# A change to a kernel

A Trainium2 kernel in Tile for eight cores. Each change is traced through the code before it is run; then its result is given, and at the end why.

## The inputs

From the reference program:

~~~python
D_MODEL = 1024
BATCH = 1
SEQ = 1024
DEPTH = 1
ATT_HEAD_DIM = 64
ATT_HEADS = (D_MODEL // 2) // ATT_HEAD_DIM
ATT_W = ATT_HEADS * ATT_HEAD_DIM
IDX_HEADS = 4
IDX_DIM = 64
TOPK_MAX = 256
Q_BLOCK = 128
HG_KDIM = 128
HG_VDIM = 128
HG_HEADS = (D_MODEL // 2) // HG_VDIM
HG_W = HG_HEADS * HG_VDIM
HG_CHUNK = 64
MIX_W = ATT_W + HG_W
D_FF = 4 * D_MODEL
ROPE_THETA = 10000.0
ALPHA = (2.0 * DEPTH) ** 0.25
BETA = (8.0 * DEPTH) ** -0.25
LN_EPS = 1e-5
RMS_EPS = 1e-6
SPLIT_SIZES = (ATT_W, ATT_W, ATT_W,
               IDX_HEADS * IDX_DIM, IDX_DIM, IDX_HEADS,
               HG_HEADS * HG_KDIM, HG_HEADS * HG_KDIM,
               HG_W, HG_W)
N_IN_COLS = sum(SPLIT_SIZES)
kernel_name = "hymba_dsa_hgrn2_deepnorm"
_drawn_inputs = setup_float32
def setup_float32(seed: int = 0) -> dict:
    key = jax.random.key(0)
    ks = jax.random.split(key, 12)
    f32 = jnp.float32
    x = jax.random.normal(ks[0], (BATCH, SEQ, D_MODEL), f32)
    w_in = jax.random.normal(ks[1], (DEPTH, D_MODEL, N_IN_COLS), f32) * D_MODEL ** -0.5
    w_o = jax.random.normal(ks[2], (DEPTH, MIX_W, D_MODEL), f32) * (MIX_W ** -0.5 * BETA)
    lb_logits = jax.random.normal(ks[3], (DEPTH + 1, HG_HEADS, HG_KDIM), f32) * 0.5
    hg_norm_g = 1.0 + 0.02 * jax.random.normal(ks[4], (DEPTH, HG_HEADS, HG_VDIM), f32)
    ln1_g = 1.0 + 0.02 * jax.random.normal(ks[5], (DEPTH, D_MODEL), f32)
    ln1_b = 0.02 * jax.random.normal(ks[6], (DEPTH, D_MODEL), f32)
    w_up = jax.random.normal(ks[7], (DEPTH, D_MODEL, D_FF), f32) * D_MODEL ** -0.5
    w_down = jax.random.normal(ks[8], (DEPTH, D_FF, D_MODEL), f32) * (D_FF ** -0.5 * BETA)
    ln2_g = 1.0 + 0.02 * jax.random.normal(ks[9], (DEPTH, D_MODEL), f32)
    ln2_b = 0.02 * jax.random.normal(ks[10], (DEPTH, D_MODEL), f32)
    return {"x": x, "w_in": w_in, "w_o": w_o, "lb_logits": lb_logits, "hg_norm_g": hg_norm_g,
            "ln1_g": ln1_g, "ln1_b": ln1_b, "w_up": w_up, "w_down": w_down,
            "ln2_g": ln2_g, "ln2_b": ln2_b}
def setup_float32(seed=0):
    import zlib
    import numpy as np
    out = dict(_drawn_inputs(seed))
    spreads = {}
    factors = {}
    for name, (base, spread) in spreads.items():
        noise = np.random.default_rng([zlib.crc32(name.encode()), seed]).standard_normal(out[name].shape)
        drawn = base * np.exp(spread * noise) if base else spread * noise
        out[name] = __import__('jax').numpy.asarray(drawn.astype(out[name].dtype))
    for name, factor in factors.items():
        out[name] = (out[name] * factor).astype(out[name].dtype)
    return out
def setup_inputs():
    return {k: jnp.asarray(v).astype(jnp.bfloat16) for k, v in setup_float32(0).items()}
~~~

## The kernel

This version passes the check below. Lines that stand in the diff are not repeated here, as marked.

~~~python
import numpy as np
from ml_dtypes import bfloat16 as BFN
# ... lines 3 to 8 stand in the diff
AX = mybir.AxisListType
ET = mybir.EngineType
ALL = [list(range(8))]
K1, K2 = 7, 7
SB = float(2.0 ** 100)
W2 = 1.25
ALPHA = float(2.0 ** 0.25)
def input_shard_spec():
    return {"x": (None, ("core_a", "core_b", "hbm"), None)}
def _consts():
    pos = np.arange(1024, dtype=np.float32)
    inv = np.power(np.float32(10000.0), -np.arange(32, dtype=np.float32) / np.float32(32))
    ang = pos[:, None] * inv[None, :]
    cos, sin = np.cos(ang), np.sin(ang)
# ... lines 23 to 29 stand in the diff
    reset = np.ones((128, 512), np.float32)
    reset[:, ::32] = 0.0
    eye = np.eye(128, dtype=np.float32)
    a_hi = np.float32(BFN(ALPHA))
    a_lo = np.float32(ALPHA) - a_hi
    return tab, cm, eye.astype(BFN), np.concatenate([tri, reset, eye * a_hi, eye * a_lo], axis=1).astype(BFN)
def kernel(tc, ins, outs):
    nc = tc.nc
    V, A, P, T, S = nc.vector, nc.scalar, nc.gpsimd, nc.tensor, nc.sync
    tab_np, cm_np, id_np, misc_np = _consts()
    tab_d = nc.inline_tensor(tab_np, "tabc")
    cm_d = nc.inline_tensor(cm_np, "cmaskc")
    id_d = nc.inline_tensor(id_np, "identc")
    misc_d = nc.inline_tensor(misc_np, "miscc")
    w_in = ins["w_in"][0].rearrange("(k p) n -> p k n", p=128)
    w_o = ins["w_o"][0].rearrange("(k p) n -> p k n", p=128)
# ... lines 46 to 52 stand in the diff
            tc.manual_schedule(engines={ET.PE, ET.Activation, ET.DVE, ET.Pool, ET.SP}):
        def sync_dep(a, b, why):
            tc.add_manual_dep(a.ins, b.ins.name,
                              mybir.DependencyInfo(mybir.DependencyClass.Sync, mybir.DependencyReason.DATA), reason=why)
        def wload(name, tag, c0, n=512):
# ... lines 58 to 72 stand in the diff
        S.dma_start(out=sm8[8:16, :], in_=ins["ln1_g"][0].rearrange("(k p) -> k p", p=128))
        S.dma_start(out=sm8[16:24, :], in_=ins["ln1_b"][0].rearrange("(k p) -> k p", p=128))
        w_f, _ = wload("w_f", "u3", 2372)
        w_k, _ = wload("w_k", "u0", 512)
        cos, sin, mcol = tab[:, 0:32], tab[:, 32:64], tab[:, 64:72]
        ones = sp.tile([128, 1], BF, name="ones")
        P.memset(ones[:], 1.0)
        t0 = sp.tile([128, 2], F32, name="t0")
        P.memset(t0[:, 0:1], 0.5)
        P.memset(t0[:, 1:2], 0.0)
        epsr = sp.tile([128, 2], F32, name="epsr")
        P.memset(epsr[:, 0:1], 1e-6)
        P.memset(epsr[:, 1:2], 1e-5)
        kx = sp.tile([128, 4, 640], BF, name="kx")
        P.memset(kx[:], 0.0)
        om = sp.tile([128, 8], F32, name="om")
        P.tensor_scalar(out=om[:], in0=mcol, scalar1=-1.0, scalar2=1.0, op0=alu.mult, op1=alu.add)
        def transposes(t, src, n, o=0):
            for i in range(n):
# ... lines 92 to 97 stand in the diff
        V.tensor_copy(xT[:], xt_ps[:])
        def rope(eng, dst, src, nh, tmp1, tmp2):
            s4 = src.rearrange("p (h t d) -> p h t d", t=2, d=32)
            a4 = tmp1.rearrange("p (h t d) -> p h t d", t=2, d=32)
            b4 = tmp2.rearrange("p (h t d) -> p h t d", t=2, d=32)
            d4 = dst.rearrange("p (h t d) -> p h t d", t=2, d=32)
            c4 = cos.unsqueeze(1).unsqueeze(1).to_broadcast([128, nh, 2, 32])
            s3 = sin.unsqueeze(1).to_broadcast([128, nh, 32])
            eng.tensor_tensor(out=a4, in0=s4, in1=c4, op=alu.mult)
            eng.tensor_tensor(out=b4[:, :, 0, :], in0=s4[:, :, 1, :], in1=s3, op=alu.mult)
            eng.tensor_tensor(out=b4[:, :, 1, :], in0=s4[:, :, 0, :], in1=s3, op=alu.mult)
            eng.tensor_tensor(out=d4[:, :, 0, :], in0=a4[:, :, 0, :], in1=b4[:, :, 0, :], op=alu.subtract)
            eng.tensor_tensor(out=d4[:, :, 1, :], in0=a4[:, :, 1, :], in1=b4[:, :, 1, :], op=alu.add)
        def proj_rows(w, n=512):
            ps = pm.tile([128, 512], F32, name="mm")
            for k in range(8):
                T.matmul(ps[:, 0:n], xT[:, k, :], w[:, k, :], start=(k == 0), stop=(k == 7))
            return ps
        def proj_cols(w):
            ps = pm.tile([128, 512], F32, name="mm")
            for h in range(4):
                for k in range(8):
# ... lines 120 to 128 stand in the diff
        ixr = sp.tile([128, 384], BF, name="ixr")
        r1 = sp.tile([128, 320], F32, name="r1", tag="h1")
        r2 = sp.tile([128, 320], F32, name="r2", tag="h2")
        rope(V, ixr[:, 256:320], ix_ps[:, 256:320], 1, r1[:, 256:320], r2[:, 256:320])
        V.tensor_copy(ixr[:, 320:384], ixr[:, 256:320])
        it_ps = tps()
        T.transpose(it_ps[:, 2, :], ixr[:, 256:384], idb[:])
        ik_mine = sp.tile([128, 128], BF, name="ik_mine")
        V.tensor_copy(ik_mine[:], it_ps[:, 2, :])
        ik_all = sp.tile([128, 8, 128], BF, name="ik_all")
        allgather(ik_all[:], ik_mine[:])
        rope(V, ixr[:, 0:256], ix_ps[:, 0:256], 4, r1[:, 0:256], r2[:, 0:256])
        iw = sp.tile([128, 4], F32, name="iw")
        V.tensor_copy(iw[:], ix_ps[:, 320:324])
        iq_ps = tps()
        transposes(iq_ps, ixr, 2)
        iqT = sp.tile([128, 2, 128], BF, name="iqT")
        A.copy(iqT[:], iq_ps[:, 0:2, :])
        T.transpose(iq_ps[:, 4, 0:24], sm8[:], idb[0:24, 0:24])
        smT = sp.tile([128, 24], F32, name="smT")
        V.tensor_copy(smT[:], iq_ps[:, 4, 0:24])
        lb = sp.tile([128, 8], F32, name="lb")
        V.tensor_tensor(out=lb[:, 0:4], in0=smT[:, 4:8], in1=smT[:, 0:4], op=alu.subtract)
        A.activation(out=lb[:, 4:8], in_=lb[:, 0:4], func=AF.Exp)
# ... lines 153 to 159 stand in the diff
            hs = (h % 2) * 64
            for c in range(2):
                mm0 = T.matmul(lg[:, c * 512:(c + 1) * 512], iqT[hs:hs + 64, h // 2, :],
                               ik_all[hs:hs + 64, c * 4:(c + 1) * 4, :], start=True, stop=True)
                if h == 0 and c == 0:
# ... lines 165 to 176 stand in the diff
        w_v, _ = wload("w_v", "u1", 1024)
        w_hq, _ = wload("w_hq", "s0", 1860)
        w_q, _ = wload("w_q", "u2", 0)
        w_i, _ = wload("w_i", "s1", 2884)
        w_g, _ = wload("w_g", "s2", 3396)
        ng = sp.tile([128, 512], BF, name="ng")
        S.dma_start(out=ng[:], in_=ins["hg_norm_g"][0].rearrange("h v -> (h v)").partition_broadcast(128))
        wo_sb = wp.tile([128, 8, 1024], BF, name="wo_sb")
        ea = sp.tile([128, 512], F32, name="ea", tag="h1")
        A.activation(out=ea[:], in_=f_ps[:], func=AF.Relu, bias=40.0)
        A.activation(out=ea[:], in_=ea[:], func=AF.Exp, scale=-1.0, bias=40.0)
        l1 = sp.tile([128, 512], F32, name="l1", tag="h2")
        A.activation(out=l1[:], in_=ea[:], func=AF.Ln, bias=1.0)
        l2 = sp.tile([128, 512], F32, name="l2", tag="h3")
        for h in range(4):
            sl = slice(h * 128, (h + 1) * 128)
# ... lines 193 to 220 stand in the diff
        cc_ = sp.tile([128, 512], F32, name="cc_", tag="h3b")
        cmx = sp.tile([128, 512], F32, name="cmx", tag="cmx")
        ed = sp.tile([128, 512], F32, name="ed", tag="ed")
        dl = sp.tile([128, 260], F32, name="dl")
        dl_all = sp.tile([128, 8, 260], F32, name="dl_all")
        hv = sp.tile([128, 512], BF, name="hv")
        qd = sp.tile([128, 512], BF, name="qd")
        qb = sp.tile([128, 512], BF, name="qb")
        q_r = sp.tile([128, 512], BF, name="q_r", tag="kqr")
# ... lines 230 to 236 stand in the diff
            A.activation(out=cmx[:], in_=cmx[:], func=AF.Exp, scale=-1.0)
            A.activation(out=ed[:], in_=cc_[:], func=AF.Exp)
            kd4 = kx[:].rearrange("p h (b s) -> p h b s", s=160)[:, :, :, 0:32]
            P.tensor_tensor(out=kd4, in0=km[:].rearrange("p (h b t) -> p h b t", h=4, t=32),
                            in1=cmx[:].rearrange("p (h b t) -> p h b t", h=4, t=32), op=alu.mult)
            tb = cc_[:].rearrange("p (h b t) -> p h b t", h=4, t=32)[:, :, :, 31]
            rr = sp.tile([128, 4, 5], F32, name="rr")
            P.memset(rr[:, :, 0:1], 0.0)
            for b in range(4):
                P.tensor_tensor(out=rr[:, :, b + 1:b + 2], in0=rr[:, :, b:b + 1], in1=tb[:, :, b:b + 1], op=alu.add)
            ee = sp.tile([128, 4, 4, 4], F32, name="ee")
            P.tensor_tensor(out=ee[:], in0=rr[:, :, 1:5].unsqueeze(3).to_broadcast([128, 4, 4, 4]),
                            in1=rr[:, :, 0:4].unsqueeze(2).to_broadcast([128, 4, 4, 4]), op=alu.subtract)
            P.tensor_scalar(out=ee[:], in0=ee[:], scalar1=0.0, scalar2=None, op0=alu.min)
# ... lines 251 to 273 stand in the diff
            for i in range(1, 4):
                P.tensor_tensor(out=kx[:, :, i * 128:i * 128 + 32 * i].rearrange("p h (j t) -> p h j t", t=32), in0=kd4[:, :, 0:i, :],
                                in1=ee[:, :, i - 1, 0:i].unsqueeze(3).to_broadcast([128, 4, i, 32]), op=alu.mult)
            P.tensor_tensor(out=qb[:].rearrange("p (h b t) -> p h b t", h=4, t=32), in0=qd[:].rearrange("p (h b t) -> p h b t", h=4, t=32),
                            in1=e0[:].unsqueeze(3).to_broadcast([128, 4, 4, 32]), op=alu.mult)
            g_ps = proj_rows(w_g)
            gsb = sp.tile([128, 512], F32, name="gsb", tag="h1")
            gs = sp.tile([128, 512], F32, name="gs", tag="h3")
            A.copy(gsb[:], g_ps[:])
            A.activation(out=gs[:], in_=g_ps[:], func=AF.Relu, bias=40.0)
            A.activation(out=gs[:], in_=gs[:], func=AF.Exp, scale=-1.0, bias=40.0)
            A.activation(out=gs[:], in_=gs[:], func=AF.Ln, bias=1.0)
            A.activation(out=gs[:], in_=gs[:], func=AF.Exp, scale=-1.0)
            at_ps = pm.tile([128, 512], F32, name="mm")
            for h in range(4):
                for i in range(4):
                    c0 = h * 128 + i * 32
                    T.matmul(at_ps[:, c0:c0 + 32], kx[:, h, i * 128:(i + 1) * 128], qd[:, c0:c0 + 32], start=True, stop=True)
            hold["at"] = at_ps
            P.tensor_tensor(out=gs[:], in0=gs[:], in1=gsb[:], op=alu.mult)
            P.tensor_tensor(out=gn[:], in0=gs[:], in1=ng[:], op=alu.mult)
        def stage_mask():
            V.tensor_tensor(out=atm[:].rearrange("p (h t) -> p h t", h=4), in0=hold["at"][:].rearrange("p (h t) -> p h t", h=4),
                            in1=tri.unsqueeze(1).to_broadcast([128, 4, 128]), op=alu.mult)
        st = sp.tile([128, 8], F32, name="st")
        am = sp.tile([128, 1024], F32, name="am", tag="am")
        V.tensor_reduce(out=st[:, 0:1], in_=acc[:], axis=AX.X, op=alu.min)
        V.tensor_tensor_reduce(out=am[:], in0=acc[:], in1=cm[:], scale=1.0, scalar=-1e30, op0=alu.add, op1=alu.max, accum_out=st[:, 1:2])
        V.tensor_scalar(out=st[:, 2:3], in0=st[:, 1:2], scalar1=st[:, 0:1], scalar2=1e-18, op0=alu.subtract, op1=alu.max)
        V.tensor_scalar(out=st[:, 3:4], in0=st[:, 2:3], scalar1=1.0 + 2.0 ** -6, scalar2=None, op0=alu.mult)
# ... lines 304 to 322 stand in the diff
            return tcur
        t1 = bisect(t0[:, 0:1], 1.0, K1, 0)
        cen = sp.tile([128, 1], F32, name="cen")
        V.tensor_scalar(out=cen[:], in0=t1, scalar1=-(2.0 ** -10), scalar2=None, op0=alu.add)
        key = sp.tile([128, 1024], BF, name="key2", tag="key2")
# ... lines 328 to 339 stand in the diff
        gts = sp.tile([128, 1024], BF, name="gts", tag="acc")
        A.activation(out=gts[:], in_=gt[:], func=AF.Copy, scale=SB, bias=-SB)
        cum = sp.tile([128, 1024], F32, name="cum", tag="am")
        V.tensor_tensor_scan(out=cum[:], data0=ones[:].to_broadcast([128, 1024]), data1=eq[:], initial=0.0, op0=alu.mult, op1=alu.add)
# ... lines 344 to 351 stand in the diff
        wus, wds = [], []
        slots = [("s3", "u3"), ("u0", "u1"), ("u2", "s0"), ("s1", "s2")]
        def ffn_load(n):
            if n == 4:
                both = sp.tile([128, 8192], BF, name="wx", tag="kvall")
                wu = both[:, 0:4096].rearrange("p (k f) -> p k f", k=8)
                wd = both[:, 4096:8192].rearrange("p (k f) -> p k f", k=4)
            else:
                su, sd = slots[n if n < 4 else n - 5]
                wu = wp.tile([128, 8, 512], BF, name=f"wu{n}", tag=su)[:]
                wd = wp.tile([128, 4, 1024], BF, name=f"wd{n}", tag=sd)[:]
            S.dma_start(out=wu, in_=w_up[:, :, n * 512:(n + 1) * 512])
            S.dma_start(out=wd, in_=w_dn[:, n * 4:(n + 1) * 4])
            wus.append(wu)
            wds.append(wd)
# ... lines 367 to 373 stand in the diff
            P.tensor_tensor(out=dpr[:], in0=dpr[:], in1=om[:].unsqueeze(2).to_broadcast([128, 8, 4]), op=alu.add)
            wsc = sp.tile([128, 8, 4], F32, name="wsc")
            P.memset(wsc[:, 6, :], 1.0)
            for c in range(5, -1, -1):
                P.tensor_tensor(out=wsc[:, c, :], in0=wsc[:, c + 1, :], in1=dpr[:, c + 1, :], op=alu.mult)
            P.tensor_tensor(out=wsc[:, 0:7, :], in0=wsc[:, 0:7, :], in1=mcol[:, 0:7].unsqueeze(2).to_broadcast([128, 7, 4]), op=alu.mult)
            s_ps = pm.tile([128, 512], F32, name="mm")
            for c in range(7):
                uc = rp.tile([128, 512], BF, name="uc", tag="hr")
                P.tensor_tensor(out=uc[:].rearrange("p (h v) -> p h v", h=4), in0=dl_all[:, c, 0:256].bitcast(BF).rearrange("p (h v) -> p h v", h=4),
                                in1=wsc[:, c, :].unsqueeze(2).to_broadcast([128, 4, 128]), op=alu.mult)
                T.matmul(s_ps[:], idb[:], uc[:], start=(c == 0), stop=(c == 6))
            s_in = sp.tile([128, 512], BF, name="s_in")
            A.copy(s_in[:], s_ps[:])
            ho_ps = pm.tile([128, 512], F32, name="mm")
            for h in range(4):
                sl = slice(h * 128, (h + 1) * 128)
                T.matmul(ho_ps[:, sl], atm[:, sl], hv[:, sl], start=True, stop=False)
                T.matmul(ho_ps[:, sl], qb[:, sl], s_in[:, sl], start=False, stop=True)
            ms = sp.tile([128, 4], F32, name="ms")
            jk = sp.tile([128, 512], BF, name="jk", tag="kqr")
            for h in range(4):
                sl = slice(h * 128, (h + 1) * 128)
                A.activation(out=jk[:, sl], in_=ho_ps[:, sl], func=AF.Square, accum_out=ms[:, h:h + 1])
            A.activation(out=ms[:], in_=ms[:], func=AF.Ln, scale=1.0 / 128, bias=epsr[:, 0:1])
            A.activation(out=ms[:], in_=ms[:], func=AF.Exp, scale=-0.5)
            hraw = sp.tile([128, 512], F32, name="hraw", tag="h5")
            for h in range(4):
                sl = slice(h * 128, (h + 1) * 128)
                A.activation(out=hraw[:, sl], in_=ho_ps[:, sl], func=AF.Copy, scale=ms[:, h:h + 1])
            P.tensor_tensor(out=mix[:, 512:1024], in0=hraw[:], in1=gn[:], op=alu.mult)
        stage_state()
        o_ps = pm.tile([128, 512], F32, name="mm")
        nmx = sp.tile([128, 8], F32, name="nmx")
        smx = sp.tile([128, 8], F32, name="smx")
        rs = sp.tile([128, 8], F32, name="rs")
        pks, pts = {}, {}
        y_ps = None
        def qk(h):
            hs = (h % 2) * 64
            s_ = pb.tile([128, 1024], F32, name="big")
            for c in range(2):
                T.matmul(s_[:, c * 512:(c + 1) * 512], qT[hs:hs + 64, h // 2, :],
                         kv_all[hs:hs + 64, c * 4:(c + 1) * 4, (h // 2) * 128:(h // 2 + 1) * 128], start=True, stop=True)
# ... lines 418 to 424 stand in the diff
            tp = tps()
            transposes(tp, pks[h], 8)
            pT = rp.tile([128, 8, 128], BF, name="pT")
            if h % 2 == 0:
                V.tensor_copy(pT[:], tp[:])
            else:
                A.copy(pT[:], tp[:])
            pts[h] = pT
        def pv(h):
            for r in range(8):
                T.matmul(o_ps[:, h * 64:(h + 1) * 64], pts[h][:, r, :], kv_all[:, r, 512 + h * 64:512 + (h + 1) * 64],
                         start=(r == 0), stop=(r == 7))
            if h % 2:
                j = h // 2
                V.reciprocal(out=rs[:, h - 1:h + 1], in_=smx[:, h - 1:h + 1])
                V.tensor_tensor(out=mix[:, j * 128:(j + 1) * 128].rearrange("p (h d) -> p h d", h=2),
                                in0=o_ps[:, j * 128:(j + 1) * 128].rearrange("p (h d) -> p h d", h=2),
                                in1=rs[:, h - 1:h + 1].unsqueeze(2).to_broadcast([128, 2, 64]), op=alu.mult)
        def ymm(lhsT, w2, start=False, stop=False):
            for c in range(2):
# ... lines 445 to 474 stand in the diff
                V.bn_stats(out=bst[:, c, :], in_=ps[:, c * 512:(c + 1) * 512])
            mv = rp.tile([128, 4], F32, name="mv")
            V.bn_aggr(out=mv[:, 0:2], in_=bst[:])
            V.tensor_scalar(out=mv[:, 3:4], in0=mv[:, 0:1], scalar1=-1.0, scalar2=None, op0=alu.mult)
            A.activation(out=mv[:, 2:3], in_=mv[:, 1:2], func=AF.Ln, bias=epsr[:, 1:2])
            A.activation(out=mv[:, 2:3], in_=mv[:, 2:3], func=AF.Exp, scale=-0.5)
# ... lines 481 to 510 stand in the diff
            h2 = rp.tile([128, 4, 128], BF, name="h2")
            V.tensor_tensor(out=h2[:], in0=hr[:], in1=hr[:], op=alu.mult)
            h2s[n] = h2
        def down(n):
            for f in range(4):
                for c in range(2):
                    T.matmul(d_ps[:, c * 512:(c + 1) * 512], h2s[n][:, f, :], wds[n][:, f, c * 512:(c + 1) * 512],
                             start=(n == 0 and f == 0), stop=(n == 7 and f == 3))
        up(0)
        for n in range(1, 8):
            up(n)
            down(n - 1)
            if n == 4:
                for a in (ahi, alo):
                    for c in range(2):
# ... lines 526 to 538 stand in the diff
~~~

## The check

Each version is built for the chip and then run in the instruction-level simulator with its race detector on. The run must end, and the outputs must be finite and agree with the reference within bounds. A version can fail by a data race, a semaphore race, a deadlock, NaN or inf, wrong values, a read of memory that it has not written, or a refusal by the build. The simulator fills memory that was never written with NaN and refuses most reads of bytes that still belong to an earlier tile. Tile gives a tile its slot at its first write; tiles of one tag take their slots in the order in which the code first writes them, while other ready work may be reordered; a deadlock over slots is found when the kernel is built.

## Change 1, to the kernel above

~~~diff
--- before.py
+++ after.py
@@ -3,6 +3,7 @@
 import concourse.bass as bass
 from concourse import mybir
 from concourse.alu_op_type import AluOpType as alu
+from concourse.dve_ops import TENSOR_ADD_SAT
 AF = mybir.ActivationFunctionType
 BF = mybir.dt.bfloat16
 F32 = mybir.dt.float32
@@ -23,7 +24,13 @@
     m = np.zeros((1024, 8), np.float32)
     for c in range(8):
         m[c * 128:(c + 1) * 128, :c] = 1.0
-    tab = np.concatenate([cos, sin, m], axis=1).astype(np.float32)
+    offs = []
+    for n, w in ((K1, 1.0), (K2, W2)):
+        for _ in range(n):
+            w = w / 2.0
+            offs += [-255.5, 0.5 * w, -0.5 * w]
+    offs = np.tile(np.array(offs, np.float32), (1024, 1))
+    tab = np.concatenate([cos, sin, m, offs], axis=1).astype(np.float32)
     idx = np.arange(1024, dtype=np.float32)
     cm = np.where(idx[None, :] <= pos[:, None], np.float32(0.0), np.float32(-1e18)).astype(BFN)
     tri = (np.arange(128)[:, None] <= np.arange(128)[None, :]).astype(np.float32)
@@ -46,7 +53,7 @@
     w_up = ins["w_up"][0].rearrange("(k p) n -> p k n", p=128)
     w_dn = ins["w_down"][0].rearrange("(k p) n -> p k n", p=128)
     with tc.sbuf_pool(name="wts", bufs=1) as wp, tc.sbuf_pool(name="act", bufs=1) as sp, \
-            tc.sbuf_pool(name="rot", bufs=2) as rp, \
+            tc.sbuf_pool(name="rot", bufs=2) as rp, tc.sbuf_pool(name="prb", bufs=3) as ap, \
             tc.tile_pool(name="psb", bufs=2, space=bass.MemoryType.PSUM) as pb, \
             tc.tile_pool(name="psm", bufs=2, space=bass.MemoryType.PSUM) as pm, \
             tc.tile_pool(name="pst", bufs=2, space=bass.MemoryType.PSUM) as pt, \
@@ -58,15 +65,15 @@
             wt = wp.tile([128, 8, n], BF, name=name, tag=tag)
             d = S.dma_start(out=wt[:], in_=w_in[:, :, c0:c0 + n])
             return wt, d
-        pid = S.partition_id()
         x_sb = sp.tile([128, 1024], BF, name="x_sb")
-        S.dma_start(out=x_sb[:], in_=ins["x"][0])
+        A.dma_start(out=x_sb[:], in_=ins["x"][0])
         idb = sp.tile([128, 128], BF, name="idb")
         A.dma_start(out=idb[:], in_=id_d[:, :])
         w_idx = wp.tile([128, 8, 324], BF, name="w_idx")
         A.dma_start(out=w_idx[:], in_=w_in[:, :, 1536:1860])
+        pid = S.partition_id()
         A.preload_act_table_set("natural_log_exp_and_others")
-        tab = sp.tile([128, 72], F32, name="tab")
+        tab = sp.tile([128, 72 + 3 * (K1 + K2)], F32, name="tab")
         S.dma_start(out=tab[:], in_=tab_d[bass.ds(pid * 128, 128), :])
         sm8 = sp.tile([24, 128], BF, name="sm8")
         S.dma_start(out=sm8[0:8, :], in_=ins["lb_logits"].rearrange("l h k -> (l h) k"))
@@ -92,6 +99,13 @@
                 T.transpose(t[:, o + i, :], src[:, i * 128:(i + 1) * 128], idb[:])
         def tps():
             return pt.tile([128, 8, 128], BF, name="tp")
+        warm = sp.tile([128, 512], BF, name="warm", tag="z0")
+        V.memset(warm[:], 0.0)
+        def warmup(n):
+            w_ps = pm.tile([128, 512], F32, name="mm")
+            for i in range(n):
+                T.matmul(w_ps[:], warm[:, 0:128], warm[:], start=(i == 0), stop=(i == n - 1))
+        warmup(6)
         xt_ps = tps()
         transposes(xt_ps, x_sb, 8)
         xT = sp.tile([128, 8, 128], BF, name="xT", tag="xT")
@@ -120,9 +134,11 @@
                     T.matmul(ps[:, h * 128:(h + 1) * 128], w[:, k, h * 128:(h + 1) * 128], xT[:, k, :],
                              start=(k == 0), stop=(k == 7))
             return ps
-        def allgather(dst, src):
-            with tc.collective(replica_groups=ALL, shared_outs=[dst], sems=1) as cc:
+        def allgather(dst, src, stream=None, before=None):
+            with tc.collective(replica_groups=ALL, shared_outs=[dst], sems=1, stream=stream) as cc:
                 (recv,) = cc.sems
+                if before:
+                    before()
                 inc = cc.remote_dma_broadcast_einops(dst, src, remote_sem=recv, repeat="R p f -> S p R f")
                 cc.wait_inc(recv, inc, acquire=[dst])
         ix_ps = proj_rows(w_idx, 324)
@@ -153,7 +169,11 @@
         V.tensor_scalar(out=lb[:, 4:8], in0=lb[:, 4:8], scalar1=1.0, scalar2=None, op0=alu.add)
         V.reciprocal(out=lb[:, 0:4], in_=lb[:, 4:8])
         V.tensor_scalar(out=lb[:, 4:8], in0=lb[:, 0:4], scalar1=-1.0, scalar2=1.0, op0=alu.mult, op1=alu.add)
-        f_ps = proj_cols(w_f)
+        f_ps = pm.tile([128, 512], F32, name="mm")
+        def f_proj(h, ks):
+            for k in ks:
+                T.matmul(f_ps[:, h * 128:(h + 1) * 128], w_f[:, k, h * 128:(h + 1) * 128], xT[:, k, :],
+                         start=(k == 0), stop=(k == 7))
         acc = sp.tile([128, 1024], F32, name="acc", tag="acc")
         for h in range(4):
             lg = pb.tile([128, 1024], F32, name="big")
@@ -165,12 +185,18 @@
                     cm = sp.tile([128, 1024], BF, name="cm", tag="cm")
                     d = S.dma_start(out=cm[:], in_=cm_d[bass.ds(pid * 128, 128), :])
                     sync_dep(d, mm0, "indexer gather first")
-            rl = rp.tile([128, 1024], F32, name="rl", tag="rl")
-            A.activation(out=rl[:], in_=lg[:], func=AF.Relu)
             if h == 0:
-                V.tensor_scalar(out=acc[:], in0=rl[:], scalar1=iw[:, 0:1], scalar2=None, op0=alu.mult)
+                V.tensor_scalar(out=acc[:], in0=lg[:], scalar1=0.0, scalar2=iw[:, 0:1], op0=alu.max, op1=alu.mult)
             else:
+                rl = rp.tile([128, 1024], F32, name="rl", tag="rl")
+                A.activation(out=rl[:], in_=lg[:], func=AF.Relu)
                 V.scalar_tensor_tensor(out=acc[:], in0=rl[:], scalar=iw[:, h:h + 1], in1=acc[:], op0=alu.mult, op1=alu.add)
+            if h == 1:
+                f_proj(0, range(0, 4))
+            if h == 2:
+                f_proj(0, range(4, 8))
+        for h in range(1, 4):
+            f_proj(h, range(8))
         misc = sp.tile([128, 896], BF, name="misc")
         S.dma_start(out=misc[:], in_=misc_d[:, :])
         tri, reset, ahi, alo = misc[:, 0:128], misc[:, 128:640], misc[:, 640:768], misc[:, 768:896]
@@ -193,28 +219,35 @@
             A.activation(out=l2[:, sl], in_=ea[:, sl], func=AF.Ln, scale=lb[:, h:h + 1], bias=1.0)
         P.tensor_tensor(out=l2[:], in0=l2[:], in1=l1[:], op=alu.subtract)
         kv_mine = sp.tile([128, 1024], BF, name="kv_mine")
-        k_ps = proj_rows(w_k)
-        k_sb = sp.tile([128, 512], F32, name="k_sb", tag="ksb")
-        A.copy(k_sb[:], k_ps[:])
+        hold = {}
         km = sp.tile([128, 512], F32, name="km")
-        A.activation(out=km[:], in_=l1[:], func=AF.Exp, scale=-1.0)
-        v_ps = proj_rows(w_v)
-        A.copy(kv_mine[:, 512:1024], v_ps[:])
         q1 = sp.tile([128, 512], F32, name="q1", tag="h4")
         q2 = sp.tile([128, 512], F32, name="q2", tag="h5")
-        k_r = sp.tile([128, 512], BF, name="k_r", tag="kqr")
-        rope(P, k_r[:], k_sb[:], 8, q1[:], q2[:])
-        P.tensor_scalar(out=km[:], in0=km[:], scalar1=-1.0, scalar2=1.0, op0=alu.mult, op1=alu.add)
-        hq_ps = proj_cols(w_hq)
-        hq = sp.tile([128, 512], F32, name="hq", tag="h1")
-        for h in range(4):
-            sl = slice(h * 128, (h + 1) * 128)
-            A.activation(out=hq[:, sl], in_=hq_ps[:, sl], func=AF.Copy, scale=lb[:, 4 + h:5 + h])
-        kt_ps = tps()
-        transposes(kt_ps, k_r, 4)
-        A.copy(kv_mine[:, 0:512].rearrange("p (a b) -> p a b", a=4), kt_ps[:, 0:4, :])
         kv_all = sp.tile([128, 8, 1024], BF, name="kv_all", tag="kvall")
-        allgather(kv_all[:], kv_mine[:])
+        def make_kv():
+            k_ps = proj_rows(w_k)
+            k_sb = sp.tile([128, 512], F32, name="k_sb", tag="ksb")
+            A.copy(k_sb[:], k_ps[:])
+            A.activation(out=km[:], in_=l1[:], func=AF.Exp, scale=-1.0)
+            v_ps = proj_rows(w_v)
+            A.copy(kv_mine[:, 512:1024], v_ps[:])
+            k_r = sp.tile([128, 512], BF, name="k_r", tag="kqr")
+            rope(P, k_r[:], k_sb[:], 8, q1[:], q2[:])
+            P.tensor_scalar(out=km[:], in0=km[:], scalar1=-1.0, scalar2=1.0, op0=alu.mult, op1=alu.add)
+            hq_ps = proj_cols(w_hq)
+            hold["hq"] = hq = sp.tile([128, 512], F32, name="hq", tag="h1")
+            for h in range(4):
+                sl = slice(h * 128, (h + 1) * 128)
+                A.activation(out=hq[:, sl], in_=hq_ps[:, sl], func=AF.Copy, scale=lb[:, 4 + h:5 + h])
+            kt_ps = tps()
+            transposes(kt_ps, k_r, 4)
+            A.copy(kv_mine[:, 0:512].rearrange("p (a b) -> p a b", a=4), kt_ps[:, 0:4, :])
+        allgather(kv_all[:], kv_mine[:], before=make_kv)
+        hq = hold["hq"]
+        seen = sp.tile([1, 16], BF, name="seen")
+        S.dma_start(out=seen[:, 0:8], in_=kv_all[0:1, 0, 0:8])
+        for k in range(0, 8, 4):
+            S.dma_start(out=wo_sb[:, k:k + 4], in_=w_o[:, k:k + 4])
         qp_ps = proj_rows(w_q)
         q_sb = sp.tile([128, 512], F32, name="q_sb", tag="ksb")
         A.copy(q_sb[:], qp_ps[:])
@@ -230,7 +263,6 @@
         qT = sp.tile([128, 4, 128], BF, name="qT")
         atm = sp.tile([128, 512], BF, name="atm")
         gn = sp.tile([128, 512], F32, name="gn", tag="h2")
-        hold = {}
         def stage_scan():
             V.tensor_tensor_scan(out=cc_[:], data0=reset, data1=l2[:], initial=0.0, op0=alu.mult, op1=alu.add)
             V.tensor_scalar(out=cmx[:], in0=cc_[:], scalar1=-80.0, scalar2=None, op0=alu.max)
@@ -251,23 +283,25 @@
             A.activation(out=ee[:], in_=ee[:], func=AF.Exp)
             e0 = sp.tile([128, 4, 4], F32, name="e0")
             A.activation(out=e0[:], in_=rr[:, :, 0:4], func=AF.Exp)
-            P.tensor_tensor(out=qd[:], in0=hq[:], in1=ed[:], op=alu.mult)
-            kf = sp.tile([128, 4, 4, 32], BF, name="kf")
-            P.tensor_tensor(out=kf[:], in0=kd4, in1=ee[:, :, 3, :].unsqueeze(3).to_broadcast([128, 4, 4, 32]), op=alu.mult)
-            P.tensor_copy(dl[:, 256:260], ee[:, :, 3, 0])
-            hv_ps = proj_rows(w_i)
-            A.copy(hv[:], hv_ps[:])
-            kft_ps = tps()
-            for h in range(4):
-                T.transpose(kft_ps[:, h, :], kf[:, h].rearrange("p b t -> p (b t)"), idb[:])
-            kfT = sp.tile([128, 4, 128], BF, name="kfT")
-            A.copy(kfT[:], kft_ps[:, 0:4, :])
-            dl_ps = pm.tile([128, 512], F32, name="mm")
-            for h in range(4):
-                T.matmul(dl_ps[:, h * 128:(h + 1) * 128], kfT[:, h, :], hv[:, h * 128:(h + 1) * 128], start=True, stop=True)
-            A.copy(dl[:, 0:256].bitcast(BF), dl_ps[:])
-            rope(P, q_r[:], q_sb[:], 8, q1[:], q2[:])
-            allgather(dl_all[:], dl[:])
+            def make_dl():
+                P.tensor_tensor(out=qd[:], in0=hq[:], in1=ed[:], op=alu.mult)
+                kf = sp.tile([128, 4, 4, 32], BF, name="kf")
+                P.tensor_tensor(out=kf[:], in0=kd4, in1=ee[:, :, 3, :].unsqueeze(3).to_broadcast([128, 4, 4, 32]), op=alu.mult)
+                P.tensor_copy(dl[:, 256:260], ee[:, :, 3, 0])
+                hv_ps = proj_rows(w_i)
+                A.copy(hv[:], hv_ps[:])
+                kft_ps = tps()
+                for h in range(4):
+                    T.transpose(kft_ps[:, h, :], kf[:, h].rearrange("p b t -> p (b t)"), idb[:])
+                kfT = sp.tile([128, 4, 128], BF, name="kfT")
+                A.copy(kfT[:], kft_ps[:, 0:4, :])
+                dl_ps = pm.tile([128, 512], F32, name="mm")
+                for h in range(4):
+                    T.matmul(dl_ps[:, h * 128:(h + 1) * 128], kfT[:, h, :], hv[:, h * 128:(h + 1) * 128], start=True, stop=True)
+                A.copy(dl[:, 0:256].bitcast(BF), dl_ps[:])
+                rope(P, q_r[:], q_sb[:], 8, q1[:], q2[:])
+            allgather(dl_all[:], dl[:], stream="state", before=make_dl)
+            S.dma_start(out=seen[:, 8:16], in_=dl_all[0:1, 0, 0:4].bitcast(BF))
             qt_ps = tps()
             transposes(qt_ps, q_r, 4)
             A.copy(qT[:], qt_ps[:, 0:4, :])
@@ -304,19 +338,21 @@
         V.reciprocal(out=st[:, 4:5], in_=st[:, 3:4])
         key = sp.tile([128, 1024], BF, name="key", tag="key")
         V.tensor_scalar(out=key[:], in0=am[:], scalar1=st[:, 0:1], scalar2=st[:, 4:5], op0=alu.subtract, op1=alu.mult)
-        V.tensor_scalar(out=am[:], in0=am[:], scalar1=st[:, 0:1], scalar2=st[:, 4:5], op0=alu.subtract, op1=alu.mult)
+        V.tensor_scalar(out=st[:, 5:6], in0=st[:, 0:1], scalar1=st[:, 4:5], scalar2=-1.0, op0=alu.mult, op1=alu.mult)
+        A.activation(out=am[:], in_=am[:], func=AF.Identity, scale=st[:, 4:5], bias=st[:, 5:6])
         junk = sp.tile([128, 1024], BF, name="junk", tag="junk")
         cnt = sp.tile([128, K1 + K2 + 1], F32, name="cnt")
         fills = {2: stage_scan, K1 + 4: stage_mask}
         def bisect(tcur, w, n, base):
             for i in range(n):
                 w = w / 2.0
-                V.tensor_scalar(out=junk[:], in0=key[:], scalar1=tcur[:], scalar2=None, op0=alu.is_ge, op1=alu.add,
+                xab = rp.tile([128, 3], F32, name="xab")
+                o = 72 + 3 * (base + i)
+                V.tensor_scalar(out=xab[:], in0=tab[:, o:o + 3], scalar1=tcur, scalar2=None, op0=alu.add)
+                V.tensor_scalar(out=junk[:], in0=key[:], scalar1=tcur, scalar2=None, op0=alu.is_ge, op1=alu.add,
                                 accum_out=cnt[:, base + i:base + i + 1])
-                sg = rp.tile([128, 1], F32, name="sg")
-                V.tensor_scalar(out=sg[:], in0=cnt[:, base + i:base + i + 1], scalar1=256.0, scalar2=w, op0=alu.is_ge, op1=alu.mult)
                 tn = rp.tile([128, 1], F32, name="tn")
-                V.scalar_tensor_tensor(out=tn[:], in0=sg[:], scalar=-0.5 * w, in1=tcur, op0=alu.add, op1=alu.add)
+                V.custom_op(TENSOR_ADD_SAT, out=tn[:], in0=cnt[:, base + i:base + i + 1], in1=xab[:, 0:1], s0=xab[:, 1:2], s1=xab[:, 2:3])
                 tcur = tn[:]
                 if base + i in fills:
                     fills[base + i]()
@@ -328,12 +364,13 @@
         V.tensor_scalar(out=key[:], in0=am[:], scalar1=cen[:], scalar2=128.0, op0=alu.subtract, op1=alu.mult)
         t3 = bisect(t0[:, 1:2], W2, K2, K1)
         wl = W2 / 2.0 ** K2
-        V.tensor_scalar(out=st[:, 5:6], in0=t3, scalar1=0.5 * wl, scalar2=None, op0=alu.add)
-        V.tensor_scalar(out=st[:, 6:7], in0=t3, scalar1=-0.5 * wl, scalar2=None, op0=alu.add)
+        st2 = sp.tile([128, 3], F32, name="st2")
+        V.tensor_scalar(out=st2[:, 0:1], in0=t3, scalar1=0.5 * wl, scalar2=None, op0=alu.add)
+        V.tensor_scalar(out=st2[:, 1:2], in0=t3, scalar1=-0.5 * wl, scalar2=None, op0=alu.add)
         gt = sp.tile([128, 1024], BF, name="gt", tag="key")
-        V.tensor_scalar(out=gt[:], in0=key[:], scalar1=st[:, 5:6], scalar2=None, op0=alu.is_ge, op1=alu.add,
+        V.tensor_scalar(out=gt[:], in0=key[:], scalar1=st2[:, 0:1], scalar2=None, op0=alu.is_ge, op1=alu.add,
                         accum_out=cnt[:, K1 + K2:K1 + K2 + 1])
-        V.tensor_scalar(out=junk[:], in0=key[:], scalar1=st[:, 6:7], scalar2=None, op0=alu.is_ge)
+        V.tensor_scalar(out=junk[:], in0=key[:], scalar1=st2[:, 1:2], scalar2=None, op0=alu.is_ge)
         eq = sp.tile([128, 1024], BF, name="eq", tag="cm")
         V.tensor_tensor(out=eq[:], in0=junk[:], in1=gt[:], op=alu.subtract)
         V.tensor_scalar(out=st[:, 7:8], in0=cnt[:, K1 + K2:K1 + K2 + 1], scalar1=-1.0, scalar2=256.0, op0=alu.mult, op1=alu.add)
@@ -344,8 +381,6 @@
         mb = sp.tile([128, 1024], BF, name="mb")
         V.scalar_tensor_tensor(out=mb[:], in0=cum[:], scalar=st[:, 7:8], in1=eq[:], op0=alu.is_le, op1=alu.mult)
         V.scalar_tensor_tensor(out=mb[:], in0=mb[:], scalar=SB, in1=gts[:], op0=alu.mult, op1=alu.add)
-        for k in range(0, 8, 4):
-            S.dma_start(out=wo_sb[:, k:k + 4], in_=w_o[:, k:k + 4])
         g2 = sp.tile([128, 4, 1024], BF, name="g2")
         for i, nme in enumerate(("ln1_g", "ln1_b", "ln2_g", "ln2_b")):
             S.dma_start(out=g2[:, i, :], in_=ins[nme][0].partition_broadcast(128))
@@ -367,7 +402,7 @@
         for n in range(4):
             ffn_load(n)
         mix = sp.tile([128, 1024], BF, name="mix")
-        mixT = sp.tile([128, 8, 128], BF, name="mixT", tag="xT")
+        mixT = sp.tile([128, 4, 128], BF, name="mixT", tag="xT")
         def stage_state():
             dpr = sp.tile([128, 8, 4], F32, name="dpr")
             P.tensor_tensor(out=dpr[:], in0=dl_all[:, :, 256:260], in1=mcol.unsqueeze(2).to_broadcast([128, 8, 4]), op=alu.mult)
@@ -418,7 +453,7 @@
             sn = rp.tile([128, 1024], F32, name="sn", tag="rl")
             V.tensor_tensor_reduce(out=sn[:], in0=s_[:], in1=mb[:], scale=-0.125, scalar=3e38, op0=alu.add, op1=alu.min,
                                    accum_out=nmx[:, h:h + 1])
-            p_ = rp.tile([128, 1024], BF, name="p_")
+            p_ = ap.tile([128, 1024], BF, name="p_")
             A.activation(out=p_[:], in_=sn[:], func=AF.Exp, scale=-1.0, bias=nmx[:, h:h + 1], accum_out=smx[:, h:h + 1])
             pks[h] = p_
         def ptrans(h):
@@ -445,30 +480,38 @@
                 T.matmul(y_ps[:, c * 512:(c + 1) * 512], lhsT, w2(c), start=start, stop=stop)
         def wo_k(k):
             return lambda c: wo_sb[:, k, c * 512:(c + 1) * 512]
-        for s in range(10):
+        mixT_h = sp.tile([128, 4, 128], BF, name="mixT_h")
+        def mix_chunk(j, eng):
+            tp = tps()
+            T.transpose(tp[:, 0, :], mix[:, j * 128:(j + 1) * 128], idb[:])
+            if eng is V:
+                V.tensor_copy(mixT[:, j, :], tp[:, 0, :])
+            else:
+                A.copy(mixT[:, j, :], tp[:, 0, :])
+        mh_ps = None
+        for s in range(11):
             if s < 8:
                 qk(s)
-            if 1 <= s <= 8:
-                ptrans(s - 1)
             if s == 8:
                 y_ps = pb.tile([128, 1024], F32, name="big")
                 ymm(ahi, lambda c: x_sb[:, c * 512:(c + 1) * 512], start=True)
                 ymm(alo, lambda c: x_sb[:, c * 512:(c + 1) * 512])
+            if 2 <= s <= 9:
+                ptrans(s - 2)
+            if s == 6:
                 mh_ps = tps()
-                transposes(mh_ps, mix[:, 512:1024], 4, 4)
-                A.copy(mixT[:, 4:8], mh_ps[:, 4:8])
+                transposes(mh_ps, mix[:, 512:1024], 4)
+                A.copy(mixT_h[:], mh_ps[:, 0:4])
+            if s == 8:
                 for k in range(4, 8):
-                    ymm(mixT[:, k, :], wo_k(k))
-            if s >= 2:
-                pv(s - 2)
+                    ymm(mixT_h[:, k - 4, :], wo_k(k))
+            if s >= 3:
+                pv(s - 3)
+        for j in range(4):
+            mix_chunk(j, V if j == 3 else A)
+            ymm(mixT[:, j, :], wo_k(j), stop=(j == 3))
         for n in range(4, 8):
             ffn_load(n)
-        ma_ps = tps()
-        transposes(ma_ps, mix, 4)
-        A.copy(mixT[:, 0:2], ma_ps[:, 0:2])
-        V.tensor_copy(mixT[:, 2:4], ma_ps[:, 2:4])
-        for k in range(4):
-            ymm(mixT[:, k, :], wo_k(k), stop=(k == 3))
         def ln_stats(ps):
             bst = rp.tile([128, 2, 6], F32, name="bst")
             for c in range(2):
@@ -481,30 +524,35 @@
             A.activation(out=mv[:, 3:4], in_=mv[:, 3:4], func=AF.Copy, scale=mv[:, 2:3])
             return mv
         def ln_norm(z, ps, mv):
-            A.activation(out=z[:, 0:512], in_=ps[:, 0:512], func=AF.Identity, scale=mv[:, 2:3], bias=mv[:, 3:4])
-            V.tensor_scalar(out=z[:, 512:1024], in0=ps[:, 512:1024], scalar1=mv[:, 0:1], scalar2=mv[:, 2:3], op0=alu.subtract, op1=alu.mult)
+            A.activation(out=z[0][:], in_=ps[:, 0:512], func=AF.Identity, scale=mv[:, 2:3], bias=mv[:, 3:4])
+            V.tensor_scalar(out=z[1][:], in0=ps[:, 512:1024], scalar1=mv[:, 2:3], scalar2=mv[:, 3:4], op0=alu.mult, op1=alu.add)
         mv1 = ln_stats(y_ps)
-        z1 = rp.tile([128, 1024], BF, name="z1", tag="p_")
+        z1 = [sp.tile([128, 512], BF, name=f"z1{c}", tag=f"z{c}") for c in range(2)]
         ln_norm(z1, y_ps, mv1)
-        zt_ps = tps()
-        transposes(zt_ps, z1, 8)
-        x1T = sp.tile([128, 8, 128], BF, name="x1T", tag="xT")
-        for k in range(8):
-            if k % 2 == 0:
-                V.tensor_scalar(out=x1T[:, k, :], in0=zt_ps[:, k, :], scalar1=smT[:, 8 + k:9 + k], scalar2=smT[:, 16 + k:17 + k],
-                                op0=alu.mult, op1=alu.add)
-            else:
-                A.activation(out=x1T[:, k, :], in_=zt_ps[:, k, :], func=AF.Identity, scale=smT[:, 8 + k:9 + k], bias=smT[:, 16 + k:17 + k])
+        x1Ts = []
+        for c in (1, 0):
+            zt_ps = tps()
+            transposes(zt_ps, z1[c], 4)
+            xt = sp.tile([128, 4, 128], BF, name=f"x1T{c}", tag=f"x1T{c}")
+            for k in range(4):
+                g_, b_ = smT[:, 8 + 4 * c + k:9 + 4 * c + k], smT[:, 16 + 4 * c + k:17 + 4 * c + k]
+                if c == 0:
+                    V.tensor_scalar(out=xt[:, k, :], in0=zt_ps[:, k, :], scalar1=g_, scalar2=b_, op0=alu.mult, op1=alu.add)
+                else:
+                    A.activation(out=xt[:, k, :], in_=zt_ps[:, k, :], func=AF.Identity, scale=g_, bias=b_)
+            x1Ts.insert(0, xt)
         x1 = sp.tile([128, 1024], BF, name="x1", tag="key2")
-        V.tensor_tensor(out=x1[:], in0=z1[:], in1=g2[:, 0, :], op=alu.mult)
-        V.tensor_tensor(out=x1[:], in0=x1[:], in1=g2[:, 1, :], op=alu.add)
+        for c in range(2):
+            sl = slice(c * 512, (c + 1) * 512)
+            V.tensor_tensor(out=x1[:, sl], in0=z1[c][:], in1=g2[:, 0, sl], op=alu.mult)
+            V.tensor_tensor(out=x1[:, sl], in0=x1[:, sl], in1=g2[:, 1, sl], op=alu.add)
         d_ps = pb.tile([128, 1024], F32, name="big")
         h2s = {}
         def up(n):
             h_ps = pm.tile([128, 512], F32, name="mm")
             for f in range(4):
                 for k in range(8):
-                    T.matmul(h_ps[:, f * 128:(f + 1) * 128], wus[n][:, k, f * 128:(f + 1) * 128], x1T[:, k, :],
+                    T.matmul(h_ps[:, f * 128:(f + 1) * 128], wus[n][:, k, f * 128:(f + 1) * 128], x1Ts[k // 4][:, k % 4, :],
                              start=(k == 0), stop=(k == 7))
             hr = rp.tile([128, 4, 128], BF, name="hr", tag="hr")
             A.activation(out=hr[:].rearrange("p a b -> p (a b)"), in_=h_ps[:], func=AF.Relu)
@@ -526,13 +574,13 @@
                         T.matmul(d_ps[:, c * 512:(c + 1) * 512], a, x1[:, c * 512:(c + 1) * 512], start=False, stop=False)
         down(7)
         mv2 = ln_stats(d_ps)
-        z2 = rp.tile([128, 1024], BF, name="z2", tag="p_")
+        z2 = [sp.tile([128, 512], BF, name=f"z2{c}", tag=f"z{c}") for c in range(2)]
         ln_norm(z2, d_ps, mv2)
         yo = sp.tile([128, 1024], BF, name="yo", tag="junk")
         for c in (1, 0):
             sl = slice(c * 512, (c + 1) * 512)
-            V.tensor_tensor(out=z2[:, sl], in0=z2[:, sl], in1=g2[:, 2, sl], op=alu.mult)
-            V.tensor_tensor(out=yo[:, sl], in0=z2[:, sl], in1=g2[:, 3, sl], op=alu.add)
+            V.tensor_tensor(out=z2[c][:], in0=z2[c][:], in1=g2[:, 2, sl], op=alu.mult)
+            V.tensor_tensor(out=yo[:, sl], in0=z2[c][:], in1=g2[:, 3, sl], op=alu.add)
         y_all = sp.tile([128, 8, 1024], BF, name="y_all", tag="kvall")
-        allgather(y_all[:], yo[:])
+        allgather(y_all[:], yo[:], stream="out")
         S.dma_start(out=outs[0][0].rearrange("(r p) f -> p r f", p=128), in_=y_all[:])
~~~

### Trace

1. The hunks in order:
 - import of `TENSOR_ADD_SAT`; `tab` widened from 72 to 114 columns by `offs`
 - new pool `prb`, 3 buffers
 - `x_sb` loaded from the Activation queue, `pid` read later
 - `warm` (tag `z0`) and six warm-up matmuls in `mm`
 - `allgather` gains `stream` and `before`
 - `f_ps` filled in pieces by `f_proj`; head 0 of `acc` read from PSUM
 - `make_kv` and `make_dl` run inside their collectives; `seen` DMAs; `wo_sb` loaded earlier
 - `am` normalised on ScalarE; bisection step rewritten; `st2`
 - `mixT` cut to 4 chunks, `mixT_h` new, head loop one step longer
 - `z1`, `x1T`, `z2` split into halves; last gather on stream `out`.

2. `offs`. The list has 3·(7+7) = 42 entries, so `tab` is 72+42 = 114 columns in the array and in the tile. `o = 72 + 3 * (base + i)`: first 72, second pass first 93, last 72+39 = 111, slice 111:114. The DMA writes all columns before any read.

3. Bisection. Does the step equal the old one? First trip: t=0.5, w=0.5, so `xab` = (-255.0, 0.75, 0.25). Count 256 gives 1.0, above 0.75; count 255 gives 0.0, below 0.25. Clamped, the result is 0.75 or 0.25, as the old `sg - 0.5w + t` gave. Second pass, first trip: w=0.625, bounds ±0.3125, inside ±0.5, so the clamp always acts. Last trip of the second pass: w=1.25/128, bounds ±0.0049. This rests on `s0` being the upper and `s1` the lower bound; the op's definition is not printed, and its name and the argument values agree with that. All operands start at partition 0, so no quadrant clash arises on VectorE.

4. `xab` and `tn` each have two slots. Trip i reads the `tn` of trip i-1 and writes another; `t1` is consumed into `cen` before the second pass starts. `tcur` is already an access pattern in both calls.

5. `am`. `A.activation(... scale=st[:, 4:5], bias=st[:, 5:6])` gives am·r - min·r. `st[:, 5:6]` is written by VectorE just before. `key` reads the old `am` first, and Tile orders that across engines. Masked entries stay near -1e18·r, finite, and the rounding change is about 1e-7 against bins near 1e-4. The later thresholds moved to `st2[:, 0:1]` and `st2[:, 1:2]`, both written before `gt` and `junk` read them.

6. Indexer. Head 0: max(lg,0)·iw on VectorE with one PSUM input, legal and equal to the Relu form. `f_proj(0, 0..3)` then `f_proj(0, 4..7)` are split by `lg` matmuls. Does a first-matmul flag fall inside the open group? The `lg` tiles lie in `psb` banks, `f_ps` in a `psm` bank; heads 1 to 3 start only after head 0's k=7. The Trainium skill's PSUM page says such a flag clears bits of its own bank only and leaves data, so finished columns stand.

7. PSUM slots. Banks: 2·2 for `big`, 2 for `mm`, 2 for `tp`, 8 in all. `mm` order: `w_ps` slot 0, `ix_ps` slot 1, `f_ps` slot 0 after the warm-up, `k_ps` slot 1 after `ix_ps` is read. `w_ps` has no reader, so it frees after its sixth matmul. `warm` is set by `V.memset` before PE reads it.

8. Collectives. `before()` runs ahead of the broadcast, so `kv_mine` is complete: columns 512:1024 from `v_ps`, 0:512 from `kt_ps`; for `dl`, 0:256 and 256:260. `hold` is now created before `make_kv`, and `hq` is taken after it. `seen` waits on SP for the gathered data; no instruction of the gather's producer follows it on SP, and all cores run the same order, so no wait circle shows. `seen[:, 8:16]` gets four fp32 viewed as eight bf16, shapes equal.

9. Head loop. At s=3: `qk(3)`, `ptrans(1)`, `pv(0)`. `p_` 1, 2, 3 are live, three slots; `p_` 4 takes the slot of 1 after `ptrans(1)`. `pT` 0 and 1 fill two slots; `pT` 2 follows `pv(0)`. At s=6 `mh_ps` reads `mix[:, 512:1024]`, written by Pool in `stage_state()`. At s=8 `y_ps` waits for head 6's `sn`, which needs no later PE work. Last, s=10: `pv(7)`. Then chunks j=0..3 write `mixT[:, j]` before `ymm`, and stop falls on j=3.

10. Tail. c=1 then c=0, each `insert(0, ...)`, leaves [x1T0, x1T1], matched by `x1Ts[k // 4][:, k % 4, :]`. For c=1, k=3 the scale is column 15 and the bias 23, inside 24. `mv[:, 3:4]` is minus mean times rstd, so the new VectorE form is right. ScalarE and VectorE read different banks of `y_ps`. `z2` reuses tags `z0`, `z1` after `x1` has read them.

11. Space. Growth: `z0`/`z1` 2048, `x1T` 2048, `mixT_h` 1024, third `p_` 2048, small tiles near 250: about 7.4 KB. Printed tiles sum, tag by tag: `wts` 65536+5184+16384 = 87104; `act` about 109184; `rot` about 16704; `prb` 6144; total about 219136 bytes, against about 211700 before. Does it fit? The skill's SBUF page gives 224 KiB active (229376) and about 208 KiB (212992) after a scratch for software descriptors. The sum lies between the two. Here every plain DMA is issued from SP or Activation, and how much scratch this build reserves, or how `sbuf_pool` packs, is not printed. This stays open.

12. Weighing. Values, order, slots and bank use all close. The riskiest new access is the clamp operand order, supported by the computed bounds in step 3. The space sum is the one real doubt: with the full scratch reserved, the build would refuse. With no failure following from the printed lines alone, a pass is forecast, with that refusal the main alternative.

Verdict before the run: it passes the check (chance of passing: 60 in 100).

### Result

The version was refused by the build.

~~~text
ValueError: Not enough space for pool "rot" with 16.3125 kb per partition, max_allocated=0 in MemoryType.SB. There was 16.15625 kb per partition left
Pool allocated at kernel.py:64
~~~

## Trying a fix

Step 11 found it. "rot" needs 16.3125 kb (its 16704 bytes), 16.15625 kb are left after `wts` and `act`, and `prb` needs 6 kb more. The missing 6304 bytes must come from dead slots: `p_` can take three, the `x1T` halves two.

~~~diff
--- before.py
+++ after.py
@@ -54,5 +54,5 @@
     w_dn = ins["w_down"][0].rearrange("(k p) n -> p k n", p=128)
     with tc.sbuf_pool(name="wts", bufs=1) as wp, tc.sbuf_pool(name="act", bufs=1) as sp, \
-            tc.sbuf_pool(name="rot", bufs=2) as rp, tc.sbuf_pool(name="prb", bufs=3) as ap, \
+            tc.sbuf_pool(name="rot", bufs=2) as rp, \
             tc.tile_pool(name="psb", bufs=2, space=bass.MemoryType.PSUM) as pb, \
             tc.tile_pool(name="psm", bufs=2, space=bass.MemoryType.PSUM) as pm, \
@@ -454,5 +454,5 @@
             V.tensor_tensor_reduce(out=sn[:], in0=s_[:], in1=mb[:], scale=-0.125, scalar=3e38, op0=alu.add, op1=alu.min,
                                    accum_out=nmx[:, h:h + 1])
-            p_ = ap.tile([128, 1024], BF, name="p_")
+            p_ = sp.tile([128, 1024], BF, name=f"p_{h}", tag=("h3b", "cmx", "ed")[h % 3])
             A.activation(out=p_[:], in_=sn[:], func=AF.Exp, scale=-1.0, bias=nmx[:, h:h + 1], accum_out=smx[:, h:h + 1])
             pks[h] = p_
@@ -534,5 +534,5 @@
             zt_ps = tps()
             transposes(zt_ps, z1[c], 4)
-            xt = sp.tile([128, 4, 128], BF, name=f"x1T{c}", tag=f"x1T{c}")
+            xt = sp.tile([128, 4, 128], BF, name=f"x1T{c}", tag=("h1", "h3")[c])
             for k in range(4):
                 g_, b_ = smT[:, 8 + 4 * c + k:9 + 4 * c + k], smT[:, 16 + 4 * c + k:17 + 4 * c + k]
~~~

Removing `prb` saves 6144 bytes and retagging the `x1T` halves 2048, so 8192 cover the missing 6304 with 1888 to spare. `cc_`, `cmx`, `ed`, `gsb` and `gs` are last read in `stage_scan`, before their slots are taken again, and `p_` keeps three slots of 2048 bytes. No wait circle follows. The remaining risk is a fault that the refusal hid: the clamp's operand order, or a race around the gathers on separate streams. Chance of passing: 82 in 100.

The patched version passed the check.

The run confirms that the build now finds room and that the whole check passes; the patched version was not run on a chip. The patch cures the overflow and keeps three slots for `p_`. "must come from dead slots" is too strong, since dropping a tile also frees bytes. What it gives up is separate storage: `p_` and the `x1T` halves now wait for the last uses of earlier tiles.

## Why change 1 failed

SBUF is charged per tag and buffer over all open pools, whether or not the tiles live at once. The Trainium skill's SBUF page subtracts the descriptor scratch and leaves about 208 KiB (212992 bytes) usable. The kernel before stood near 211712 and fitted; the change added about 7424. The message puts the limit 160 bytes lower than 212992, a remainder the printed tiles do not explain.

On a chip. The build refuses this version, so no program exists and nothing reaches a chip.

The trace in hindsight. Step 11 had the numbers and declined the conclusion. Its sum, 219136, recounts. It set this against 224 KiB and 208 KiB, then let "every plain DMA is issued from SP or Activation" and the unprinted packing keep the larger limit alive. Nothing printed releases the descriptor scratch when no DMA is issued from GpSimd.

The same step's figure for the kernel before, about 211700, fits under about 212,800 with roughly 1.1 KB spare, so growth of 7.4 KB overran it. The excess on the trace's own figures is 219136 - 212992 = 6144 bytes. Step 12 called the space sum "the one real doubt" and still ranked it beneath a pass, although the arithmetic pointed to refusal. The clamp operand order, which it called the riskiest new access, was no fault: the patched version keeps it and passed.

To carry over. When a change adds tags or buffers in SBUF, or enlarges the largest tile of a tag, add up the slots of all open pools in bytes and compare with the roughly 208 KiB the Trainium skill gives as usable, not with 224 KiB, even if no DMA is issued from GpSimd.
